# A change to a kernel

A Trainium2 kernel in raw Bass for eight cores. Each change is traced through the code before it is run; then its result is given, and at the end why.

## The inputs

From the reference program:

~~~python
D_MODEL = 1024
BATCH = 4
SEQ = 4096
DEPTH = 1
DEC_BATCH = 16
DEC_SEQ = 32
CHUNK = 64
GLA_HEADS = 4
GLA_DK = 128
GLA_DV = 256
GLA_KEY = GLA_HEADS * GLA_DK
GLA_VAL = GLA_HEADS * GLA_DV
GLA_RANK = 16
GLA_TAU = 16.0
CONV_DIM = D_MODEL
CONV_W = 3
D_FF = -(-8 * D_MODEL // (3 * 256)) * 256
N_MOD = 6
EPS = 1e-6
IN_SIZES = (GLA_KEY, GLA_KEY, GLA_VAL, GLA_VAL, GLA_RANK, CONV_DIM, CONV_DIM, CONV_DIM, D_MODEL, D_MODEL)
IN_DIM = sum(IN_SIZES)
def setup_inputs(seed: int = 0) -> dict:
    key = jax.random.key(seed)
    ks = jax.random.split(key, 24)
    f32 = jnp.float32
    D = D_MODEL
    def nrm(k, shape, scale):
        return jax.random.normal(k, shape, f32) * scale
    return {
        'x_prompt': nrm(ks[0], (BATCH, SEQ, D), 1.0),
        'x_sample': nrm(ks[1], (DEC_BATCH, DEC_SEQ, D), 1.0),
        'c_prompt': nrm(ks[2], (BATCH, D), 1.0),
        'c_sample': nrm(ks[3], (DEC_BATCH, D), 1.0),
        'state_gla': nrm(ks[4], (DEPTH, DEC_BATCH, GLA_HEADS, GLA_DK, GLA_DV), 0.5),
        'cache_conv': nrm(ks[5], (DEPTH, DEC_BATCH, CONV_W - 1, CONV_DIM), 1.0),
        'w_mod': nrm(ks[6], (DEPTH, D, N_MOD * D), 0.5 * D ** -0.5),
        'b_mod': nrm(ks[7], (DEPTH, N_MOD * D), 0.02),
        'norm1_g': 1.0 + nrm(ks[8], (DEPTH, D), 0.02),
        'w_in': nrm(ks[9], (DEPTH, D, IN_DIM), D ** -0.5),
        'w_alpha': nrm(ks[10], (DEPTH, GLA_RANK, GLA_KEY), GLA_RANK ** -0.5),
        'b_alpha': nrm(ks[11], (DEPTH, GLA_KEY), 0.02),
        'gla_norm_g': 1.0 + nrm(ks[12], (DEPTH, GLA_DV), 0.02),
        'w_gla_out': nrm(ks[13], (DEPTH, GLA_VAL, D), GLA_VAL ** -0.5),
        'conv_w': nrm(ks[14], (DEPTH, CONV_W, CONV_DIM), CONV_W ** -0.5),
        'conv_b': nrm(ks[15], (DEPTH, CONV_DIM), 0.02),
        'w_conv_out': nrm(ks[16], (DEPTH, CONV_DIM, D), CONV_DIM ** -0.5),
        'w_o': nrm(ks[17], (DEPTH, D, D), D ** -0.5),
        'norm2_g': 1.0 + nrm(ks[18], (DEPTH, D), 0.02),
        'w_ffn_in': nrm(ks[19], (DEPTH, D, 2 * D_FF), D ** -0.5),
        'w_ffn_out': nrm(ks[20], (DEPTH, D_FF, D), D_FF ** -0.5),
        'norm_f_g': 1.0 + nrm(ks[21], (D,), 0.02),
    }
~~~

## The kernel

This version passes the check below. Parts that the changes do not touch are left out, as marked.

~~~python
# ... lines 1 to 3 stand in the diff
import concourse.mybir as mybir
from concourse.bass_utils import run_bass_kernel_spmd
F32 = mybir.dt.float32
BF16 = mybir.dt.bfloat16
AF = mybir.ActivationFunctionType
ALU = mybir.AluOpType
AX = mybir.AxisListType
D = 1024
KT = 8
IN_DIM = 8208
DFF = 2816
NH = 4
EPS = 1e-6
O_Q, O_K, O_V, O_G, O_A, O_CB, O_CC, O_CH, O_GA, O_GB = 0, 512, 1024, 2048, 3072, 3088, 4112, 5136, 6160, 7184
# ... lines 18 to 21 left out
TM = 2112
TX = 2114
GRP = [(0, 512), (512, 384), (896, 384), (1280, 384), (1664, 448)]
NG = 5
GTILES = [[0, 1, 2, 3], [4, 5, 6], [7, 8, 9], [10, 11, 12], [13, 14, 15, 16]]
TGRP = [g for g in range(NG) for _ in GTILES[g]]
NPB = 4
FM_PARTS = [("q", 4), ("k", 4), ("cb", 8), ("cc", 8), ("ch", 8), ("ga", 8), ("gb", 8), ("go", 8), ("co", 8), ("f1", 44), ("md", 32)]
FM_OFF = {}
_o = 0
for _n, _c in FM_PARTS:
    FM_OFF[_n] = _o
    _o += _c
N_FM = _o
class Reg:
    __slots__ = ("name", "lw", "rd", "ov")
    def __init__(self, name):
        self.name = name
        self.lw = None
        self.rd = []
        self.ov = []
def overlap(a, b):
    a.ov.append(b)
    b.ov.append(a)
class Op:
    __slots__ = ("eng", "fn", "deps", "signal", "count", "dma", "dsem", "dval", "idx", "tag", "pos")
# ... lines 48 to 53 left out
        self.dma = dma
        self.dsem = None
        self.dval = 0
class Prog:
# ... lines 58 to 64 left out
    def op(self, eng, fn, reads=(), writes=(), dma=False, pe_acc=False):
# ... lines 66 to 116 left out
    def emit(self, nc, es, final_wait_eng="sp"):
        sems = {e: es.enter_context(nc.semaphore("s_" + e)) for e in self.ENGS}
        dsems = {e: [es.enter_context(nc.semaphore("d_%s%d" % (e, i))) for i in range(self.NDMA[e])]
# ... lines 120 to 164 left out
def build():
# ... lines 166 to 172 left out
    xp = din("xp", (NPB * 512, D))
# ... lines 174 to 178 left out
    wfm_d = din("wfm", (N_FM, 128, KT * 128))
    wa_d = din("wa", (128, KT * 16))
    w_mod = din("w_mod", (D, 6 * D))
    w_in = din("w_in", (D, IN_DIM))
    w_alpha = din("w_alpha", (16, 512))
# ... lines 184 to 195 left out
    cp_o = dout("cp", (2, D))
    ss_o = dout("ss", (2, NH, 128, 256))
    cs_o = dout("cs", (4, D))
    es = ExitStack()
    with es:
        def sb(name, shape, dt=F32):
            return es.enter_context(nc.sbuf_tensor("sb_" + name, list(shape), dt))
        NW = 13
        wring = sb("wring", (128, NW, 1024), BF16)
        wregs = [Reg("w%d" % i) for i in range(NW)]
        held = set()
        wctr = [0]
        A0 = 0
        C0 = KT * TX * 2
        B0 = 17 * 4096
        D0 = B0 + KT * TM * 2
# ... lines 212 to 215 left out
        def view(off, nbytes, dt=BF16):
            v = arena[:, off // 2:(off + nbytes) // 2]
            return v if dt == BF16 else v.bitcast(F32)
        def mreg(name, ranges, grp_):
            r = Reg(name)
            regions.append((r, ranges, grp_))
            return r
# ... lines 223 to 226 left out
        hT = view(A0, KT * TX * 2).rearrange("p (k t) -> p k t", k=KT)
        r_hT = fm_regs("hT", A0, KT, TX, GRP, "hT")
        r_hTh = mreg("hTh", [(A0 + (k * TX + TM) * 2, A0 + (k * TX + TX) * 2) for k in range(KT)], "hT")
# ... lines 230 to 246 left out
        actT = view(D0, 11 * TM * 2).rearrange("p (k t) -> p k t", k=11)
        r_act = fm_regs("act", D0, 11, TM, GRP, "act")
        def ring(name, off, nbytes, n, grp_, dt=BF16):
            vs, rs = [], []
            for i in range(n):
                vs.append(view(off + i * nbytes, nbytes, dt))
# ... lines 253 to 272 stand in the diff
            kdP.append(view(o_, 4096).rearrange("p (h t) -> p h t", h=NH))
            r_kdP.append([mreg("kdP%d_%d" % (i, h), [(o_ + h * 1024, o_ + (h + 1) * 1024)], "pre") for h in range(NH)])
        bcP, r_bcP = [], []
        for i in range(2):
# ... lines 277 to 283 stand in the diff
        bcM, r_bcM = ring("bcM", D0, TM * 4, 2, "gate", F32)
        aT = view(D0 + 40960, TM * 2)
        r_aT = [mreg("aT%d" % i, [(D0 + 40960 + c0 * 2, D0 + 40960 + (c0 + n) * 2)], "gate") for i, (c0, n) in enumerate([(i * 512, 512) for i in range(4)] + [(TP, 64)])]
        gsg, r_gsg = ring("gsg", D0, 2048, 17, "gsg")
        gB1 = view(D0 + 34816, 8192, F32).rearrange("p (a d) -> p a d", a=2)
        r_gB1 = [mreg("gB1_%d" % i, [(D0 + 34816 + i * 4096, D0 + 34816 + (i + 1) * 4096)], "gB1") for i in range(2)]
# ... lines 290 to 297 stand in the diff
        vtm, r_vtm = ring("vtm", U0 + 4096, 2048, 2, "gla")
        ojunk = view(U0 + 14336, 2048)
        r_ojunk = [mreg("ojunk%d" % h, [(U0 + 14336 + h * 512, U0 + 14336 + (h + 1) * 512)], "gla") for h in range(NH)]
        grow = view(U0, 8192, F32).rearrange("p (a d) -> p a d", a=2)
        r_grow = [mreg("grow%d" % i, [(U0 + i * 4096, U0 + (i + 1) * 4096)], "grow") for i in range(2)]
        ubr, r_ubr = ring("ubr", U0 + 8192, 2056, 2, "conv", F32)
        NU4 = 2 + GRP[4][1] - 64 + 34 * 2
# ... lines 305 to 310 stand in the diff
        r_gB2 = [mreg("gB2_%d" % i, [(U0 + 8192 + i * 4096, U0 + 8192 + (i + 1) * 4096)], "late") for i in range(2)]
        for ia in range(len(regions)):
            ra, rga, ga_ = regions[ia]
            for ib in range(ia + 1, len(regions)):
                rb, rgb, gb_ = regions[ib]
                if ga_ != gb_ and any(l1 < h2 and l2 < h1 for (l1, h1) in rga for (l2, h2) in rgb):
                    overlap(ra, rb)
        wa = sb("wa", (128, KT, 16), BF16); r_wa = Reg("wa")
        walpha = sb("walpha", (16, 512), BF16); r_walpha = Reg("walpha")
# ... lines 320 to 327 left out
        cTf = sb("cTf", (128, KT, 3)); r_cTf = Reg("cTf")
        cTb = sb("cTb", (128, KT, 3), BF16); r_cTb = Reg("cTb")
        modT = sb("modT", (128, 4, KT, 3)); r_modT = [Reg("modT%d" % i) for i in range(4)]
        consts = sb("consts", (128, 4)); r_consts = Reg("consts")
        onesb = sb("onesb", (128, 1), BF16); r_onesb = Reg("onesb")
        nbal = sb("nbal", (128, 4)); r_nbal = Reg("nbal")
# ... lines 334 to 340 stand in the diff
        rstdo = sb("rstdo", (128, 2, 4)); r_rstdo = [Reg("rstdo%d" % i) for i in range(2)]
        prevS = sb("prevS", (128, KT, 4)); r_prevS = Reg("prevS")
        ulastS = sb("ulastS", (128, KT, 4)); r_ulastS = Reg("ulastS")
        ulastP = sb("ulastP", (128, KT, 2)); r_ulastP = Reg("ulastP")
        aTp = sb("aTp", (16, 2, 512), BF16); r_aTp = [Reg("aTp%d" % i) for i in range(2)]
        NT4 = 4
        tmpB = sb("tmpB", (128, NT4, 512)); r_tmpB = [Reg("tmpB%d" % i) for i in range(NT4)]
        psum = es.enter_context(nc.psum_tensor("psum", [128, 8, 512], F32))
        r_ps = [Reg("ps%d" % i) for i in range(8)]
        ps_ctr = [0]
        def newbank():
            i = ps_ctr[0] % 8
            ps_ctr[0] += 1
            return i
# ... lines 355 to 360 left out
        def psf(b):
            return psum[:, b, :]
        def psf2(b):
            return psum[:, b:b + 2, :].rearrange("p a b -> p (a b)")
        def psb(b):
            return psum[:, b, :].bitcast(BF16)
        sel = sb("sel", (3, 2, 128)); r_sel = Reg("sel")
        ctr = {}
        def rot(name, n):
            i = ctr.get(name, 0) % n
            ctr[name] = ctr.get(name, 0) + 1
            return i
        def dma(eng, out, in_, reads, writes):
            return P.op(eng, lambda e: e.dma_start(out=out, in_=in_), reads=reads, writes=writes, dma=True)
        def act(out, in_, func, reads, writes, bias=None, scale=None, accum_out=None):
            kw = {}
            if bias is not None:
                kw["bias"] = bias
            if scale is not None:
                kw["scale"] = scale
            if accum_out is not None:
                kw["accum_out"] = accum_out
            return P.op("act", lambda e: e.activation(out=out, in_=in_, func=func, **kw), reads=reads, writes=writes)
        def tt(out, in0, in1, op, reads, writes, eng="dve"):
            return P.op(eng, lambda e: e.tensor_tensor(out=out, in0=in0, in1=in1, op=op), reads=reads, writes=writes)
        def ts(out, in0, s1, s2, op0, op1, reads, writes, eng="dve"):
            if s2 is None:
                return P.op(eng, lambda e: e.tensor_scalar(out=out, in0=in0, scalar1=s1, scalar2=None, op0=op0), reads=reads, writes=writes)
            return P.op(eng, lambda e: e.tensor_scalar(out=out, in0=in0, scalar1=s1, scalar2=s2, op0=op0, op1=op1), reads=reads, writes=writes)
        def stt(out, in0, scalar, in1, op0, op1, reads, writes, eng="dve"):
            return P.op(eng, lambda e: e.scalar_tensor_tensor(out=out, in0=in0, scalar=scalar, in1=in1, op0=op0, op1=op1), reads=reads, writes=writes)
        def cp(out, in_, reads, writes, eng="dve"):
            return P.op(eng, lambda e: e.tensor_copy(out=out, in_=in_), reads=reads, writes=writes)
        def mm(out, lhsT, rhs, start, stop, reads, writes):
            return P.op("pe", lambda e: e.matmul(out, lhsT=lhsT, rhs=rhs, start=start, stop=stop), reads=reads, writes=writes)
        def tr(out, in_, ident, reads, writes):
            return P.op("pe", lambda e: e.transpose(out=out, in_=in_, identity=ident), reads=reads, writes=writes)
        class W:
# ... lines 399 to 401 left out
            def lhs(self, k):
                return wring[:, self.s, k * 128:(k + 1) * 128]
            def row(self, c0, n):
                return wring[:, self.s, c0:c0 + n]
        def wslot():
            while True:
                s = wctr[0] % NW
# ... lines 409 to 417 stand in the diff
            dma("pool", wring[:, s, :], src, reads=[], writes=[wregs[s]])
            return W(s)
        def run(g):
            for _ in g:
                pass
        def interleave(*gens):
# ... lines 424 to 430 left out
        def merge(gens):
            lists = [g for g in gens if g is not None]
            while lists:
                for g in list(lists):
                    try:
                        next(g)
                    except StopIteration:
                        lists.remove(g)
        def spread(gens):
            todo = [[g, n, 0] for g, n in gens]
            while todo:
                e = min(todo, key=lambda x: (x[2] + 0.5) / x[1])
                try:
                    next(e[0])
                    e[2] += 1
                except StopIteration:
                    todo.remove(e)
        def chain(*gens):
            for g in gens:
                yield from g
# ... lines 451 to 460 left out
        cp(cTb[:], cTf[:], [r_cTf], [r_cTb])
        ts(nbal[:], vecs[:, V_BAL:V_BAL + 4], -1.0, None, ALU.mult, None, [r_vecs], [r_nbal])
        cp(identb[:], identf[:], [r_identf], [r_identb])
        def setup_late():
            dma("sp", rmask[:], rmask_d[:, :], [], [r_rmask])
            dma("sp", maskT[:], maskT_d[:, :], [], [r_maskT])
# ... lines 467 to 474 stand in the diff
                    u = wfm("md", pi * 8 + kk)
                    b = bank()
                    for k in range(KT):
# ... lines 478 to 483 stand in the diff
                    for s_ in range(3):
                        stt(modT[:, mi, :, s_], modT[:, mi, :, s_], 1.0, vecs[:, voff:voff + 8], ALU.add, ALU.mult,
                            [r_modT[mi], r_vecs], [r_modT[mi]])
        def mod_tm_gen():
            cp(sel[0:3, 0, :], identf[0:3, 0:1].broadcast_to([3, 128]), [r_identf], [r_sel])
            cp(sel[0:3, 1, 0:32], identf[0:3, 1:2].broadcast_to([3, 32]), [r_identf], [r_sel])
            cp(sel[0:3, 1, 32:64], identf[0:3, 2:3].broadcast_to([3, 32]), [r_identf], [r_sel])
            for six, gB, r_gB, bo in ((2, gB1, r_gB1, 0), (5, gB2, r_gB2, D)):
# ... lines 492 to 497 left out
                for hf in range(2):
                    tt(grow[0:3, 0, hf * 512:(hf + 1) * 512], psf(6 + hf)[0:3, :], grow[0:3, 1, hf * 512:(hf + 1) * 512], ALU.add, [r_ps[6 + hf], r_grow[1]], [r_grow[0]])
                yield
                for ty in range(2):
                    R = 128 if ty == 0 else 64
                    for hf in range(2):
                        b = 6 + hf
# ... lines 505 to 510 stand in the diff
            n = len(tiles)
# ... lines 512 to 519 stand in the diff
            yield
            for j, (xi, xo, R) in enumerate(srcs):
                act(xnP[xo][0:R, :], xin[xi][0:R, :], AF.Square, [r_xin[xi]], [r_xnP[xo], r_ssq[gi]], accum_out=ssq[0:R, gi * 4 + j:gi * 4 + j + 1])
                yield
            act(rstd[:, c0:c1], ssq[:, c0:c1], AF.Ln, [r_ssq[gi], r_consts], [r_rstd[gi]], scale=1.0 / D, bias=consts[:, 0:1])
            act(rstd[:, c0:c1], rstd[:, c0:c1], AF.Exp, [r_rstd[gi]], [r_rstd[gi]], scale=-0.5)
            yield
            for j, (xi, xo, R) in enumerate(srcs):
                ts(xnP[xo][0:R, :], xin[xi][0:R, :], rstd[0:R, c0 + j:c0 + j + 1], None, ALU.mult, None, [r_xin[xi], r_rstd[gi]], [r_xnP[xo]])
                if j % 2 == 1:
                    yield
        def norm_b(i, dst, dregs, col0):
# ... lines 532 to 534 left out
            for kp in range(4):
# ... lines 536 to 543 left out
                for kk in range(2):
                    k = kp * 2 + kk
                    runs = [(0, np_, 0)]
                    if ns:
                        runs += [(np_, 32, 1), (np_ + 32, 32, 2)]
                    for (c, n, seq) in runs:
# ... lines 550 to 556 stand in the diff
                yield
        def norm_t(i):
            if i < NPB:
                return norm_b(i, hTp[i % 3], r_hTp[i % 3], 0)
            g = i - NPB
# ... lines 562 to 568 stand in the diff
            st = pb % 2
            b = newbank()
            for k in range(KT):
                mm(psf(b)[0:16, :], wa[:, k, :], hTp[pb % 3][:, k, :], k == 0, k == KT - 1, [r_wa, r_hTp[pb % 3][k]], [r_ps[b]])
            cp(aTp[:, st, :], psf(b)[0:16, :], [r_ps[b]], [r_aTp[st]])
            yield
            for h in range(NH):
                ti = rot("tmpB", NT4)
                b = newbank()
                mm(psf(b), walpha[:, h * 128:(h + 1) * 128], aTp[:, st, :], True, True, [r_walpha, r_aTp[st]], [r_ps[b]])
                act(tmpB[:, ti, :], psf(b), AF.Exp, [r_ps[b], r_nbal], [r_tmpB[ti]], scale=-1.0, bias=nbal[:, h:h + 1])
                act(tmpB[:, ti, :], tmpB[:, ti, :], AF.Ln, [r_tmpB[ti], r_consts], [r_tmpB[ti]], bias=consts[:, 1:2])
                P.op("dve", lambda e, h=h, ti=ti: e.tensor_tensor_scan(out=bcP[st][:, h, :], data0=consts[:, 1:2].broadcast_to([128, 512]), data1=tmpB[:, ti, :],
# ... lines 582 to 589 stand in the diff
            for h in range(NH):
                b = newbank()
                for k in range(KT):
                    mm(psf(b), wk[h].lhs(k), hTp[pb % 3][:, k, :], k == 0, k == KT - 1, [wk[h].reg, r_hTp[pb % 3][k]], [r_ps[b]])
                ti = rot("tmpB", NT4)
# ... lines 595 to 636 stand in the diff
                    tr(psb(b)[:, k * 128:(k + 1) * 128], Gbf[h][:, k * 128:(k + 1) * 128], identb[:, :], [r_Gbf[h], r_identb], [r_ps[b]])
                tt(GT[:, :, h * 128:(h + 1) * 128], psb(b).rearrange("p (k d) -> p k d", k=KT), modT[:, 1, :, 0:1].broadcast_to([128, KT, 128]), ALU.mult,
                   [r_ps[b], r_modT[1]], [r_GT])
                yield
            b = newbank()
            ti = rot("tmpB", NT4)
# ... lines 643 to 658 left out
        def gate_a():
            for gi_, (c0, n) in enumerate(GRP):
                b = newbank()
                for k in range(KT):
                    mm(psf(b)[0:16, 0:n], wa[:, k, :], hT[:, k, c0:c0 + n], k == 0, k == KT - 1, [r_wa, r_hT[k][gi_]], [r_ps[b]])
                rg = [r_aT[i] for i, (a0, an) in enumerate(GG) if a0 < c0 + n and c0 < a0 + an]
                cp(aT[0:16, c0:c0 + n], psf(b)[0:16, 0:n], [r_ps[b]], rg)
                yield
        def gate_h(h):
            bi = h % 2
            for i, (c0, n) in enumerate(GG):
                ti = rot("tmpB", NT4)
                b = newbank()
                mm(psf(b)[:, 0:n], walpha[:, h * 128:(h + 1) * 128], aT[0:16, c0:c0 + n], True, True, [r_walpha, r_aT[i]], [r_ps[b]])
                act(tmpB[:, ti, 0:n], psf(b)[:, 0:n], AF.Exp, [r_ps[b], r_nbal], [r_tmpB[ti]], scale=-1.0, bias=nbal[:, h:h + 1])
                act(tmpB[:, ti, 0:n], tmpB[:, ti, 0:n], AF.Ln, [r_tmpB[ti], r_consts], [r_tmpB[ti]], bias=consts[:, 1:2])
                m0 = 0 if n == 512 else 512
                P.op("dve", lambda e, c0=c0, n=n, m0=m0, ti=ti: e.tensor_tensor_scan(out=bcM[bi][:, c0:c0 + n], data0=rmask[:, m0:m0 + n], data1=tmpB[:, ti, 0:n],
                                                                                     initial=0.0, op0=ALU.mult, op1=ALU.add),
                     reads=[r_rmask, r_tmpB[ti]], writes=[r_bcM[bi]])
                yield
            act(eb[:, h, 0:16], bcM[bi][:, 127:TP:128], AF.Exp, [r_bcM[bi]], [r_eb[h]], scale=-1.0 / 16)
            act(eb[:, h, 16:18], bcM[bi][:, TP + 31:TM:32], AF.Exp, [r_bcM[bi]], [r_eb[h]], scale=-1.0 / 16)
        def qk_h(h, wq, wk):
            bi = h % 2
            for w_, OUT, r_OUT, is_q in ((wq, qdT, r_qd, True), (wk, kdT, r_kd, False)):
                for gi_, (c0, n) in enumerate(GRP):
# ... lines 686 to 688 left out
                    ti = rot("tmpB", NT4)
# ... lines 690 to 697 left out
        def g_gen(wg):
            for t in range(17):
                c0, R = tile_cols(t)
                g_ = TGRP[t]
                for hf in range(2):
# ... lines 703 to 705 left out
                    ti = rot("tmpB", NT4)
# ... lines 707 to 711 left out
        def mbank():
            return [2, 3, 6, 7][rot("mbank", 4)]
        def gla_V(t, wv, hf):
            c0, R = tile_cols(t)
            g_ = TGRP[t]
            if hf == 0:
                gst[t]["vi"] = rot("vtm", 2)
            vi = gst[t]["vi"]
            b = mbank()
            for k in range(KT):
                mm(psf(b)[0:R, :], hT[:, k, c0:c0 + R], wv[k].row(hf * 512, 512), k == 0, k == KT - 1, [r_hT[k][g_], wv[k].reg], [r_ps[b]])
# ... lines 723 to 729 stand in the diff
            gst[t] = {"si": si}
            bA, bB = 4, 5
            for h in range(NH):
                mm(psf(bA)[0:R, h * R:(h + 1) * R], kdT[:, h, c0:c0 + R], qdT[:, h, c0:c0 + R], True, True, [r_kd[h][t], r_qd[h][t]], [r_ps[bA]])
            for h in range(NH):
                tr(psb(bB)[0:R, h * 128:(h + 1) * 128], kdT[:, h, c0:c0 + R], identb[:, :], [r_kd[h][t], r_identb], [r_ps[bB]])
            mk, r_mk = (maskT, r_maskT) if R == 128 else (maskS, r_maskS)
# ... lines 737 to 749 stand in the diff
            gst[t]["ob"] = [0, 1]
            for h in range(NH):
                bo = gst[t]["ob"][h // 2]
                ob = psf(bo)[:, (h % 2) * 256:(h % 2 + 1) * 256]
                mm(ob[0:R, :], sTm[si][0:R, h * R:(h + 1) * R], vtm[vi][0:R, h * 256:(h + 1) * 256], True, False, [r_sTm[si], r_vtm[vi]], [r_ps[bo]])
                if t < NPT:
                    mm(ob[0:R, :], qdT[:, h, c0:c0 + R], Sbf[:, h, :], False, True, [r_qd[h][t], r_Sbf[h]], [r_ps[bo]])
                else:
                    for s in range(2):
                        mm(ob[32 * s:32 * s + 32, :], qdT[:, h, c0 + 32 * s:c0 + 32 * s + 32], Sbfs[:, s, h, :], False, True,
                           [r_qd[h][t], r_Sbfs[s]], [r_ps[bo]])
        def gla_U(t):
            for h in range(NH):
                pv = psf(4 + h // 2)[:, (h % 2) * 256:(h % 2 + 1) * 256]
                if t == 0:
# ... lines 765 to 775 stand in the diff
            so = rot("so", 2)
            gst[t]["so"] = so
            for h in range(NH):
                if t < NPT - 1:
                    act(Sbf[:, h, :], S32[:, h, :], AF.Copy, [r_S32[h], r_eb[h]], [r_Sbf[h]], scale=eb[:, h, t:t + 1])
# ... lines 781 to 803 left out
        def gla_gen(wv):
# ... lines 805 to 808 left out
            for step in range(n + 3):
# ... lines 810 to 815 left out
                if a is not None:
                    gla_V(a, wv, 0)
                    yield
                    gla_V(a, wv, 1)
                    yield
                if b is not None:
# ... lines 822 to 829 stand in the diff
                        gla_U(b)
                    if d is not None:
                        gla_C(d)
                    yield
                    yield from gla_N(b)
# ... lines 835 to 839 left out
        def conv_gen(bank):
            n4 = GRP[4][1] - 64
            Us = ub4[:, 2 + n4:NU4].rearrange("p (s t) -> p s t", s=2)
            for c in range(KT):
# ... lines 844 to 897 left out
                for g in range(4):
                    cu(g)
                    cx, r_cx = taps(g)
                    yield
                    cv(g, cx, r_cx)
                    if g == 3:
                        cx, r_cx = taps(4)
# ... lines 905 to 919 stand in the diff
                for g, (c0, n) in enumerate(GRP):
                    prev = None
                    for i in range(2):
                        wg_, wy = ws[2 * i], ws[2 * i + 1]
                        bg = bank()
                        for k in range(KT):
                            mm(psf(bg)[:, 0:n], wg_.lhs(k), hT[:, k, c0:c0 + n], k == 0, k == KT - 1, [wg_.reg, r_hT[k][g]], [r_ps[bg]])
                        ti = rot("tmpB", NT4)
# ... lines 928 to 944 left out
        def wo_gen(wo, filler):
            xv = [xnb_[0], xnb_[1]] + [tmpB[:, i, :].bitcast(BF16) for i in range(2)]
            xg = [r_xnb[0], r_xnb[1], r_tmpB[0], r_tmpB[1]]
            st = {}
# ... lines 949 to 960 left out
            def stats(t):
# ... lines 962 to 964 left out
                xi = rot("xnb4", 4)
# ... lines 966 to 969 left out
            def scale(t):
                R = tile_cols(t)[1]
                xi, gi = st[t]
                ts(xv[xi][0:R, :], xres[0:R, t, :], rstd[0:R, gi * 4:gi * 4 + 1], None, ALU.mult, None, r_xres[t] + [r_rstd[gi]], [xg[xi]])
            def post(t):
                c0, R = tile_cols(t)
                g_ = TGRP[t]
                xi, gi = st[t]
                for (k0, nk, on_act) in ((0, 4, True), (4, 2, True), (6, 2, False)):
# ... lines 979 to 982 left out
                    for kk in range(nk):
                        k = k0 + kk
                        for (co, nn, seq) in ([(0, 128, 0)] if R == 128 else [(0, 32, 1), (32, 32, 2)]):
                            o_ = h2T[:, k, c0 + co:c0 + co + nn]
# ... lines 987 to 1004 left out
        def ffn1_gen(part):
            for j in range(11):
                jj = part * 11 + j
                w1, w2 = wfm("f1", jj), wfm("f1", 22 + jj)
                for g, (c0, n) in enumerate(GRP):
# ... lines 1010 to 1012 left out
                    ti = rot("tmpB", NT4)
# ... lines 1014 to 1019 left out
        def ffn2_gen(part):
# ... lines 1021 to 1026 left out
            st = {}
# ... lines 1028 to 1032 left out
            for t in range(17):
# ... lines 1034 to 1046 left out
                if part == 1:
                    gi = rot("ssq", 4)
                    sc = gi * 4
                    st[t] = gi
                    xi = rot("xnb", 2)
                    act(xnb_[xi][0:R, :], xres[0:R, t, :], AF.Square, r_xres[t], [r_xnb[xi], r_ssq[gi]], accum_out=ssq[0:R, sc:sc + 1])
                    act(rstd[0:R, sc:sc + 1], ssq[0:R, sc:sc + 1], AF.Ln, [r_ssq[gi], r_consts], [r_rstd[gi]], scale=1.0 / D, bias=consts[0:R, 0:1])
                    act(rstd[0:R, sc:sc + 1], rstd[0:R, sc:sc + 1], AF.Exp, [r_rstd[gi]], [r_rstd[gi]], scale=-0.5)
                yield
# ... lines 1056 to 1097 stand in the diff
            else:
                interleave(qk_h(h, wq[h], wk[h]), pre_final_a())
            if h + 2 < NH:
                wq.append(wfm("q", h + 2))
# ... lines 1102 to 1128 stand in the diff
        wo = [wrow(w_o[k * 128:(k + 1) * 128, :]) for k in range(KT)]
        f1 = ffn1_gen(0)
        run(wo_gen(wo, f1))
        run(f1)
        run(ffn2_gen(0))
        run(ffn1_gen(1))
# ... lines 1135 to 1142 left out
def prepare_inputs(ncores, x_prompt, x_sample, c_prompt, c_sample, state_gla, cache_conv, w_mod, b_mod, norm1_g,
# ... lines 1144 to 1170 left out
    parts = []
# ... lines 1172 to 1183 left out
    wfm = np.ascontiguousarray(np.concatenate(parts, axis=0))
    wa = np.ascontiguousarray(wi[:, O_A:O_A + 16].reshape(KT, 128, 16).transpose(1, 0, 2).reshape(128, KT * 16))
# ... lines 1186 to 1188 left out
    for c in range(ncores):
        sq, hf = c // 2, c % 2
# ... lines 1191 to 1202 left out
def assemble(ncores, res):
# ... lines 1204 to 1212 left out
    for c in range(ncores):
        r = res[c]
        sq, hf = c // 2, c % 2
# ... lines 1216 to 1232 left out
~~~

## The check

Each version is built for the chip and then run in the instruction-level simulator with its race detector on. The run must end, and the outputs must be finite and agree with the reference within bounds. A version can fail by a data race, a semaphore race, a deadlock, NaN or inf, wrong values, a read of memory that it has not written, or a refusal by the build. The simulator fills memory that was never written with NaN and refuses most reads of bytes that still belong to an earlier tile.

## Change 1, to the kernel above

~~~diff
--- before.py
+++ after.py
@@ -1,3 +1,4 @@
+import itertools
 import numpy as np
 from contextlib import ExitStack
 import concourse.bass as bass
@@ -253,20 +254,17 @@
                 rs.append(mreg("%s%d" % (name, i), [(off + i * nbytes, off + (i + 1) * nbytes)], grp_))
             return vs, rs
         xnP, r_xnP = ring("xnP", B0, 2048, 16, "pre")
-        for o_, n_ in ((C0, 3), (C0 + 30720, 1)):
+        for o_, n_ in ((C0, 3), (C0 + 30720, 2), (D0 + 16384, 2), (D0 + 37888, 4)):
             xa, xb = ring("xnQ%d" % o_, o_, 2048, n_, "pre")
             xnP, r_xnP = xnP + xa, r_xnP + xb
-        NXN = 20
         hTp, r_hTp = [], []
-        for i in range(3):
-            o_ = D0 + 21504 + i * 8192
-            hTp.append(view(o_, 8192).rearrange("p (k t) -> p k t", k=KT))
-            r_hTp.append([mreg("hTp%d_%d" % (i, k), [(o_ + k * 1024, o_ + (k + 1) * 1024)], "pre") for k in range(KT)])
+        for c_ in (1536, 512, 1024):
+            hTp.append(hT[:, :, c_:c_ + 512])
+            r_hTp.append([mreg("hTp%d_%d" % (c_, k), [(A0 + (k * TX + c_) * 2, A0 + (k * TX + c_ + 512) * 2)], "pre") for k in range(KT)])
         S32 = view(D0 + 34816, 4096, F32).rearrange("p (h v) -> p h v", h=NH)
         r_S32 = [mreg("S32_%d" % h, [(D0 + 34816 + h * 1024, D0 + 34816 + (h + 1) * 1024)], "gla") for h in range(NH)]
         Sbf = view(D0 + 38912, 2048).rearrange("p (h v) -> p h v", h=NH)
         r_Sbf = [mreg("Sbf_%d" % h, [(D0 + 38912 + h * 512, D0 + 38912 + (h + 1) * 512)], "gla") for h in range(NH)]
-        G32, r_G32 = ring("G32", C0 + 6144, 4096, NH, "pre", F32)
         kdP, r_kdP = [], []
         for i in range(2):
             o_ = C0 + 22528 + i * 4096
@@ -277,7 +275,7 @@
             o_ = D0 + i * 8192
             bcP.append(view(o_, 8192, F32).rearrange("p (h t) -> p h t", h=NH))
             r_bcP.append([mreg("bcP%d_%d" % (i, h), [(o_ + h * 2048, o_ + (h + 1) * 2048)], "pre") for h in range(NH)])
-        kdtmP, r_kdtmP = ring("kdtmP", D0 + 16384, 1024, 5, "pre")
+        kdtmP, r_kdtmP = ring("kdtmP", C0 + 6144, 1024, 16, "pre")
         GT = view(C0 + 6144, 8192).rearrange("p (k d) -> p k d", k=KT)
         r_GT = mreg("GT", [(C0 + 6144, C0 + 6144 + 8192)], "fin")
         Gbf, r_Gbf = ring("Gbf", C0 + 22528, 2048, NH, "fin")
@@ -290,8 +288,6 @@
         Sbfs = view(C0 + 17408, 4096).rearrange("p (s h v) -> p s h v", s=2, h=NH)
         r_Sbfs = [mreg("Sbfs%d" % s, [(C0 + 17408 + s * 2048, C0 + 17408 + (s + 1) * 2048)], "gla") for s in range(2)]
         s0s, r_s0s = ring("s0s", C0 + 21504, 4096, 2, "gla", F32)
-        Xs = view(C0 + 29696, 4096, F32)
-        r_X = mreg("X", [(C0 + 29696, C0 + 33792)], "gla")
         sTm, r_sTm = ring("sTm", D0 + 40960, 1024, 2, "gla")
         kdtm, r_kdtm = ring("kdtm", D0 + 43008, 1024, 2, "gla")
         ogb, r_ogb = ring("ogb", U0, 2048, 2, "gla")
@@ -305,6 +301,13 @@
         ub4 = view(U0 + 12304, NU4 * 4, F32)
         r_ub4 = mreg("ub4", [(U0 + 12304, U0 + 12304 + NU4 * 4)], "conv")
         xin, r_xin = ring("xin", U0, 4096, 4, "xin", F32)
+        xin2, r_xin2 = ring("xinB", D0 + 21504, 4096, 4, "xin", F32)
+        xin, r_xin = xin + xin2, r_xin + r_xin2
+        for s_ in (9, 11, 0):
+            xin.append(wring[:, s_:s_ + 2, :].rearrange("p a b -> p (a b)").bitcast(F32))
+            r_xin.append(Reg("xinW%d" % s_))
+            overlap(r_xin[-1], wregs[s_])
+            overlap(r_xin[-1], wregs[s_ + 1])
         xnb_, r_xnb = ring("xnb", U0, 2048, 2, "late")
         tmpA, r_tmpA = ring("tmpA", U0 + 4096, 2048, 2, "late", F32)
         gB2 = view(U0 + 8192, 8192, F32).rearrange("p (a d) -> p a d", a=2)
@@ -334,7 +337,6 @@
         ssq = sb("ssq", (128, 16)); r_ssq = [Reg("ssq%d" % i) for i in range(4)]
         rstd = sb("rstd", (128, 16)); r_rstd = [Reg("rstd%d" % i) for i in range(4)]
         nbP = sb("nbP", (128, 2, 4)); r_nbP = [Reg("nbP%d" % i) for i in range(2)]
-        deP = sb("deP", (128, 2, 4)); r_deP = [Reg("deP%d" % i) for i in range(2)]
         ksum = sb("ksum", (128, 4)); r_ksum = Reg("ksum")
         eb = sb("eb", (128, NH, 18)); r_eb = [Reg("eb%d" % h) for h in range(NH)]
         ssqo = sb("ssqo", (128, 2, 4)); r_ssqo = [Reg("ssqo%d" % i) for i in range(2)]
@@ -409,9 +411,9 @@
                 wctr[0] += 1
                 if s not in held:
                     return s
-        def wfm(part, i):
+        def wfm(part, i, after=()):
             s = wslot()
-            dma("pool", wring[:, s, :], wfm_d[FM_OFF[part] + i], reads=[], writes=[wregs[s]])
+            dma("pool", wring[:, s, :], wfm_d[FM_OFF[part] + i], reads=after, writes=[wregs[s]])
             return W(s)
         def wrow(src):
             s = wslot()
@@ -467,8 +469,7 @@
             dma("sp", maskS[:], maskS_d[:, :], [], [r_maskS])
             dma("sp", flag[:], flag_d[:, :], [], [r_flag])
             dma("sp", gn[:], gn_d[:, :], [], [r_gn])
-            dma("pool", wa[:], wa_d.rearrange("p (k c) -> p k c", c=16), [], [r_wa])
-            dma("pool", walpha[:], w_alpha[:, :], [], [r_walpha])
+        mdregs = []
         def mod_fm_gen(parts, bank=newbank):
             for (pi, six, mi) in parts:
                 for kk in range(8):
@@ -478,6 +479,7 @@
                         mm(psf(b)[:, 0:3], u.lhs(k), cTb[:, k, :], k == 0, k == KT - 1, [u.reg, r_cTb], [r_ps[b]])
                     col = V_BMOD + six * 8 + kk
                     ts(modT[:, mi, kk, :], psf(b)[:, 0:3], vecs[:, col:col + 1], None, ALU.add, None, [r_ps[b], r_vecs], [r_modT[mi]])
+                    mdregs.append(u.reg)
                     yield
                 if mi in (1, 3):
                     voff = V_N1 if mi == 1 else V_N2
@@ -505,6 +507,7 @@
                         mm(psf(b)[0:R, :], sel[0:3, ty, 0:R], grow[0:3, 0, hf * 512:(hf + 1) * 512], True, True, [r_sel, r_grow[0]], [r_ps[b]])
                         act(gB[0:R, ty, hf * 512:(hf + 1) * 512], psf(b)[0:R, :], AF.Copy, [r_ps[b]], [r_gB[ty]])
                     yield
+        xlast = [0]
         def norm_a(i, after=[]):
             tiles = blk_tiles(i)
             gi = rot("ssq", 4)
@@ -512,8 +515,9 @@
             c0, c1 = gi * 4, gi * 4 + n
             srcs = []
             for j, (src, R) in enumerate(tiles):
-                xi = rot("xin", 4)
-                xo = rot("xnP", NXN)
+                xi = 8 + j if i == NPB + NG - 2 else rot("xin", 8)
+                xlast[0] = xi
+                xo = rot("xnP", 16) if i < NPB else 16 + rot("xnM", 11)
                 dma("sp", xin[xi][0:R, :], src, after, [r_xin[xi]])
                 srcs.append((xi, xo, R))
             xts[i] = [(xo, R) for (_, xo, R) in srcs]
@@ -550,7 +554,7 @@
                         o_ = dst[:, k, col0 + c:col0 + c + n]
                         i_ = psb(b)[:, kk * 512 + c:kk * 512 + c + n]
                         rr = [r_ps[b], r_modT[1], r_modT[0]]
-                        if kp % 2 == 0:
+                        if k in (0, 2, 5):
                             act(o_, i_, AF.Identity, rr, [dregs[k]], scale=modT[:, 1, k, seq:seq + 1], bias=modT[:, 0, k, seq:seq + 1])
                         else:
                             ts(o_, i_, modT[:, 1, k, seq:seq + 1], modT[:, 0, k, seq:seq + 1], ALU.mult, ALU.add, rr, [dregs[k]])
@@ -562,7 +566,7 @@
             return norm_b(i, hT, [r_hT[k][g] for k in range(KT)], GRP[g][0])
         def blk_tiles(i):
             if i < NPB:
-                return [(xp[(i * 4 + j) * 128:(i * 4 + j + 1) * 128, :], 128) for j in range(4)]
+                return [(xp[((NPB - 1 - i) * 4 + j) * 128:((NPB - 1 - i) * 4 + j + 1) * 128, :], 128) for j in range(4)]
             return [(xm[t * 128:(t + 1) * 128, :], 128) if t < NPT else (xs[:, :], 64) for t in GTILES[i - NPB]]
         xts = {}
         def pre_gate(pb):
@@ -582,8 +586,10 @@
                                                                         initial=0.0, op0=ALU.mult, op1=ALU.add),
                      reads=[r_consts, r_tmpB[ti]], writes=[r_bcP[st][h]])
                 yield
-            ts(nbP[:, st, :], bcP[st][:, :, 511], -1.0 / 16, None, ALU.mult, None, r_bcP[st], [r_nbP[st]])
-            act(deP[:, st, :], nbP[:, st, :], AF.Exp, [r_nbP[st]], [r_deP[st]])
+            if pb == 0:
+                ts(nbP[:, st, :], bcP[st][:, :, 511], -1.0 / 16, None, ALU.mult, None, r_bcP[st], [r_nbP[st]])
+            else:
+                stt(nbP[:, st, :], bcP[st][:, :, 511], -1.0 / 16, nbP[:, 1 - st, :], ALU.mult, ALU.add, r_bcP[st] + [r_nbP[1 - st]], [r_nbP[st]])
             yield
         def pre_keys(pb, wk):
             st = pb % 2
@@ -595,42 +601,35 @@
                 act(tmpB[:, ti, :], bcP[st][:, h, :], AF.Exp, [r_bcP[st][h], r_nbP[st]], [r_tmpB[ti]], scale=1.0 / 16, bias=nbP[:, st, h:h + 1])
                 tt(kdP[st][:, h, :], psf(b), tmpB[:, ti, :], ALU.mult, [r_ps[b], r_tmpB[ti]], [r_kdP[st][h]])
                 yield
-        def pre_state(pb):
+        def pre_ktm(pb):
             st = pb % 2
-            kts = []
             for t in range(4):
-                ki = rot("kdtmP", 5)
-                kts.append(ki)
+                ki = pb * 4 + t
                 b = newbank()
                 for h in range(NH):
                     tr(psb(b)[:, h * 128:(h + 1) * 128], kdP[st][:, h, t * 128:(t + 1) * 128], identb[:, :], [r_kdP[st][h], r_identb], [r_ps[b]])
-                act(kdtmP[ki], psb(b)[:, 0:512], AF.Copy, [r_ps[b]], [r_kdtmP[ki]])
-                if t % 2 == 1:
-                    yield
-            bk = newbank()
-            for h in range(NH):
-                for t in range(4):
-                    mm(psf(bk)[:, h:h + 1], kdtmP[kts[t]][:, h * 128:(h + 1) * 128], onesb[:, :], t == 0, t == 3, [r_kdtmP[kts[t]], r_onesb], [r_ps[bk]])
-            if pb == 0:
-                cp(ksum[:], psf(bk)[:, 0:4], [r_ps[bk]], [r_ksum])
-            else:
-                tt(ksum[:], ksum[:], deP[:, st, :], ALU.mult, [r_ksum, r_deP[st]], [r_ksum])
-                tt(ksum[:], psf(bk)[:, 0:4], ksum[:], ALU.add, [r_ps[bk], r_ksum], [r_ksum])
+                cp(kdtmP[ki], psb(b)[:, 0:512], [r_ps[b]], [r_kdtmP[ki]])
+                yield
+        def pre_state():
+            NT = NPB * 4
+            xs_ = [xts[j // 4][j % 4][0] for j in range(NT)]
             for h in range(NH):
                 b = newpair()
                 for hf in range(2):
-                    for t in range(4):
-                        xo = xts[pb][t][0]
-                        mm(psf(b + hf), kdtmP[kts[t]][:, h * 128:(h + 1) * 128], xnP[xo][:, hf * 512:(hf + 1) * 512], t == 0, t == 3,
-                           [r_kdtmP[kts[t]], r_xnP[xo]], [r_ps[b + hf]])
-                if pb == 0:
-                    cp(G32[h], psf2(b), [r_ps[b], r_ps[b + 1]], [r_G32[h]])
-                else:
-                    stt(G32[h], G32[h], deP[:, st, h:h + 1], psf2(b), ALU.mult, ALU.add, [r_G32[h], r_deP[st], r_ps[b], r_ps[b + 1]], [r_G32[h]])
-                yield
+                    for j in range(NT):
+                        mm(psf(b + hf), kdtmP[j][:, h * 128:(h + 1) * 128], xnP[xs_[j]][:, hf * 512:(hf + 1) * 512], j == 0, j == NT - 1,
+                           [r_kdtmP[j], r_xnP[xs_[j]]], [r_ps[b + hf]])
+                        if j % 8 == 7:
+                            yield
+                    (act(Gbf[h][:, hf * 512:(hf + 1) * 512], psf(b + hf), AF.Copy, [r_ps[b + hf]], [r_Gbf[h]]) if hf else
+                     cp(Gbf[h][:, hf * 512:(hf + 1) * 512], psf(b + hf), [r_ps[b + hf]], [r_Gbf[h]]))
+            b = newbank()
+            for h in range(NH):
+                for j in range(NT):
+                    mm(psf(b)[:, h:h + 1], kdtmP[j][:, h * 128:(h + 1) * 128], onesb[:, :], j == 0, j == NT - 1, [r_kdtmP[j], r_onesb], [r_ps[b]])
+            cp(ksum[:], psf(b)[:, 0:4], [r_ps[b]], [r_ksum])
+            yield
         def pre_final_a():
-            for h in range(NH):
-                act(Gbf[h], G32[h], AF.Copy, [r_G32[h]], [r_Gbf[h]])
             for h in range(NH):
                 b = newbank()
                 for k in range(KT):
@@ -723,7 +722,7 @@
             if hf == 0:
                 act(vtm[vi][0:R, 0:512], psf(b)[0:R, :], AF.Copy, [r_ps[b]], [r_vtm[vi]])
             else:
-                cp(vtm[vi][0:R, 512:1024], psf(b)[0:R, :], [r_ps[b]], [r_vtm[vi]])
+                act(vtm[vi][0:R, 512:1024], psf(b)[0:R, :], AF.Copy, [r_ps[b]], [r_vtm[vi]])
         def gla_A(t):
             c0, R = tile_cols(t)
             si = rot("sm", 2)
@@ -737,13 +736,13 @@
             tt(sTm[si][0:R, 0:NH * R].rearrange("p (h i) -> p h i", h=NH), psf(bA)[0:R, 0:NH * R].rearrange("p (h i) -> p h i", h=NH),
                mk[0:R, 0:R].unsqueeze(1).broadcast_to([R, NH, R]), ALU.mult, [r_ps[bA], r_mk], [r_sTm[si]])
             act(kdtm[si][0:R, :], psb(bB)[0:R, 0:512], AF.Copy, [r_ps[bB]], [r_kdtm[si]])
-        def gla_S(t, s):
+        def gla_S(t, s, bks=(4, 5)):
             R = tile_cols(t)[1]
             vi, si = gst[t]["vi"], gst[t]["si"]
             p0, p1 = (0, R) if s is None else (32 * s, 32 * s + 32)
             for h in range(NH):
-                mm(psf(4 + h // 2)[:, (h % 2) * 256:(h % 2 + 1) * 256], kdtm[si][p0:p1, h * 128:(h + 1) * 128], vtm[vi][p0:p1, h * 256:(h + 1) * 256], True, True,
-                   [r_kdtm[si], r_vtm[vi]], [r_ps[4 + h // 2]])
+                mm(psf(bks[h // 2])[:, (h % 2) * 256:(h % 2 + 1) * 256], kdtm[si][p0:p1, h * 128:(h + 1) * 128], vtm[vi][p0:p1, h * 256:(h + 1) * 256], True, True,
+                   [r_kdtm[si], r_vtm[vi]], [r_ps[bks[h // 2]]])
         def gla_O(t):
             c0, R = tile_cols(t)
             vi, si = gst[t]["vi"], gst[t]["si"]
@@ -765,11 +764,10 @@
                     tt(S32[:, h, :], S32[:, h, :], pv, ALU.add, [r_S32[h], r_ps[4 + h // 2]], [r_S32[h]])
                 else:
                     stt(S32[:, h, :], S32[:, h, :], eb[:, h, t - 1:t], pv, ALU.mult, ALU.add, [r_S32[h], r_eb[h], r_ps[4 + h // 2]], [r_S32[h]])
-        def gla_X(s):
-            X3 = Xs.rearrange("p (h v) -> p h v", h=NH)
-            tt(Xs, psum[:, 4:6, :].rearrange("p a b -> p (a b)"), s0s[s], ALU.add, [r_ps[4], r_ps[5], r_s0s[s]], [r_X])
-            for h in range(NH):
-                act(s0s[s][:, h * 256:(h + 1) * 256], X3[:, h, :], AF.Copy, [r_X, r_eb[h]], [r_s0s[s]], scale=eb[:, h, 16 + s:17 + s])
+        def gla_X(s, bks):
+            for h in range(NH):
+                stt(s0s[s][:, h * 256:(h + 1) * 256], psf(bks[h // 2])[:, (h % 2) * 256:(h % 2 + 1) * 256], eb[:, h, 16 + s:17 + s], s0s[s][:, h * 256:(h + 1) * 256],
+                    ALU.mult, ALU.add, [r_ps[bks[h // 2]], r_eb[h], r_s0s[s]], [r_s0s[s]])
             dma("sp", ss_o[s].rearrange("h p v -> p h v"), s0s[s].rearrange("p (h v) -> p h v", h=NH), [r_s0s[s]], [])
         def gla_N(t):
             R = tile_cols(t)[1]
@@ -822,8 +820,9 @@
                     if b == NPT:
                         gla_O(b)
                         for s in range(2):
-                            gla_S(b, s)
-                            gla_X(s)
+                            bks = (4, 5) if s == 0 else (mbank(), mbank())
+                            gla_S(b, s, bks)
+                            gla_X(s, bks)
                     else:
                         gla_S(b, None)
                         gla_O(b)
@@ -905,15 +904,16 @@
                     yield
                 cv(4, cx, r_cx)
                 yield
-        def cache_out(src, nrow, regs_src, dst):
+        def cache_out(src, nrow, regs_src, dst, bank):
             for half in range(2):
-                b = newbank()
+                b = bank()
                 for cc_ in range(4):
                     c = half * 4 + cc_
                     tr(psf(b)[0:nrow, cc_ * 128:(cc_ + 1) * 128], src[:, c, :], identf[:, :], [regs_src, r_identf], [r_ps[b]])
                 ti = rot("tmpB", NT4)
                 cp(tmpB[0:nrow, ti, :], psf(b)[0:nrow, :], [r_ps[b]], [r_tmpB[ti]])
                 dma("sp", dst[:, half * 512:(half + 1) * 512], tmpB[0:nrow, ti, :], [r_tmpB[ti]], [])
+                yield
         def y_gen(bank):
             for c in range(KT):
                 ws = [wfm("ga", c), wfm("go", c), wfm("gb", c), wfm("co", c)]
@@ -1056,42 +1056,55 @@
             if part == 1:
                 final(16)
         run(norm_a(0))
-        setup_late()
+        dma("pool", wa[:], wa_d.rearrange("p (k c) -> p k c", c=16), [], [r_wa])
+        dma("pool", walpha[:], w_alpha[:, :], [], [r_walpha])
         run(mod_fm_gen([(0, 0, 0), (1, 1, 1)]))
         wk = []
         for h in range(NH):
             u = wfm("k", h)
             held.add(u.s)
             wk.append(u)
-        na1 = norm_a(1, [r_modT[0]])
-        next(na1)
+        NBK = NPB + NG
+        nas = [None] * NBK
+        def begin(i):
+            if i < NBK and nas[i] is None:
+                nas[i] = norm_a(i, ldafter[0])
+                next(nas[i])
+                ldafter[0] = [r_xin[xlast[0]]]
+        ldafter = [[mdregs[11]]]
+        begin(1)
+        begin(2)
         run(norm_t(0))
-        spread([(na1, 8), (pre_gate(0), 6)])
-        NBK = NPB + NG
-        for s_ in range(-1, NBK - 1):
+        cp(hT[:, :, TM:TX], hTp[0][:, :, 510:512], r_hTp[0], [r_hTh])
+        spread([(pre_gate(0), 6), (nas[1], 7)])
+        state = pre_state()
+        spread([(norm_t(1), 4), (pre_keys(0, wk), 4), (nas[2], 7)])
+        for s_ in range(0, NBK - 2):
             parts = []
+            begin(s_ + 3)
+            begin(s_ + 4)
+            parts.append((norm_t(s_ + 2), 4))
             if s_ + 3 < NBK:
-                parts.append((norm_a(s_ + 3), 8))
-            if s_ + 2 < NBK:
-                parts.append((norm_t(s_ + 2), 4))
-            if 0 <= s_ < NPB:
+                parts.append((nas[s_ + 3], 7))
+            if 0 < s_ < NPB:
                 parts.append((pre_keys(s_, wk), 4))
-            if 0 < s_ + 1 < NPB:
+            if s_ + 1 < NPB:
                 parts.append((pre_gate(s_ + 1), 6))
             if 0 <= s_ - 1 < NPB:
-                parts.append((pre_state(s_ - 1), 6))
+                parts.append((pre_ktm(s_ - 1), 4))
+            if s_ >= NPB + 1:
+                parts.append((itertools.islice(state, 5), 5))
             spread(parts)
-            if s_ == NPB - 1:
-                cp(hT[:, :, TM:TX], hTp[(NPB - 1) % 3][:, :, 510:512], r_hTp[(NPB - 1) % 3], [r_hTh])
+        setup_late()
         b = newbank()
-        ti = rot("xin", 4)
+        ti = rot("xin", 8)
         dma("sp", xin[ti][0:4, :], cc0_d[:, :], [], [r_xin[ti]])
         for c in range(KT):
             tr(psf(b)[:, c * 4:(c + 1) * 4], xin[ti][0:4, c * 128:(c + 1) * 128], identf[0:4, 0:4], [r_xin[ti], r_identf], [r_ps[b]])
         cp(prevS[:], psf(b)[:, 0:KT * 4].rearrange("p (c f) -> p c f", f=4), [r_ps[b]], [r_prevS])
-        run(gate_a())
-        run(gate_h(0))
-        wq = [wfm("q", h) for h in range(2)]
+        spread([(gate_a(), 5), (itertools.islice(state, 3), 3)])
+        spread([(gate_h(0), 5), (state, 4)])
+        wq = [wfm("q", h, [r_hT[0][1]]) for h in range(2)]
         for h in range(NH):
             if h + 1 < NH:
                 interleave(qk_h(h, wq[h], wk[h]), gate_h(h + 1))
@@ -1102,27 +1115,32 @@
         held.clear()
         for s in range(2):
             dma("sp", s0s[s].rearrange("p (h v) -> p h v", h=NH), s0_d[s].rearrange("h p v -> p h v"), [], [r_s0s[s]])
+        for s in range(2):
+            cp(Sbfs[:, s, :, :], s0s[s].rearrange("p (h v) -> p h v", h=NH), [r_s0s[s]], [r_Sbfs[s]])
+            for h in range(NH):
+                act(s0s[s][:, h * 256:(h + 1) * 256], s0s[s][:, h * 256:(h + 1) * 256], AF.Copy, [r_s0s[s], r_eb[h]], [r_s0s[s]], scale=eb[:, h, 16 + s:17 + s])
         wg = [wrow(w_in[k * 128:(k + 1) * 128, O_G:O_G + D]) for k in range(KT)]
         run(g_gen(wg))
+        conv = conv_gen(mbank)
+        next(conv)
         wv = []
         for k in range(KT):
             u = wrow(w_in[k * 128:(k + 1) * 128, O_V:O_V + D])
             held.add(u.s)
             wv.append(u)
+        next(conv)
+        next(conv)
+        next(conv)
+        next(conv)
         run(pre_final_b(wv))
-        for s in range(2):
-            cp(Sbfs[:, s, :, :], s0s[s].rearrange("p (h v) -> p h v", h=NH), [r_s0s[s]], [r_Sbfs[s]])
-        conv = conv_gen(mbank)
         gla = gla_gen(wv)
-        spread([(gla, 114), (conv, 80)])
+        spread([(gla, 114), (conv, 75)])
         held.clear()
         for h in range(NH):
             dma("sp", sp_o[h, :, :], S32[:, h, :], [r_S32[h]], [])
-        cache_out(ulastS, 4, r_ulastS, cs_o)
-        cache_out(ulastP, 2, r_ulastP, cp_o)
         def ybank():
             return rot("ybank", 6)
-        merge([y_gen(ybank), chain(mod_tm_gen(), mod_fm_gen([(2, 3, 2), (3, 4, 3)], ybank))])
+        merge([y_gen(ybank), chain(mod_tm_gen(), cache_out(ulastS, 4, r_ulastS, cs_o, ybank), cache_out(ulastP, 2, r_ulastP, cp_o, ybank), mod_fm_gen([(2, 3, 2), (3, 4, 3)], ybank))])
         for t in range(17):
             R = 128 if t < NPT else 64
             dma("sp", xres[0:R, t, :], x_src(t), [], r_xres[t])
~~~

### Trace

1. The diff, in order.
- `itertools` import.
- `xnP` grows to 27 slots, and `NXN` and `G32` go.
- `hTp` becomes windows of `hT` at columns 1536, 512 and 1024.
- `kdtmP` becomes 16 slots at C0+6144. `Xs` and `deP` go.
- `xin` grows to 11 slots: 4 at U0, 4 at D0+21504, and 3 over `wring` slots 9-10, 11-12 and 0-1.
- `wfm` gains `after`; the `wa` and `walpha` loads move ahead of the rest of `setup_late`, which moves after the loop; `mdregs` is new.
- `norm_a` takes new slot rules, and `norm_b` a new engine split.
- Prefix blocks go in reverse order, with a cumulative `nbP`.
- `pre_ktm` and one long `pre_state` replace the per-block state.
- `gla_V` copies on ACT; `gla_S` and `gla_X` take banks, and the state is pre-scaled by `eb`.
- `cache_out` is a generator; the driver is rescheduled; `conv` is started early.

2. Space inside the arena. C0=33824 and B0=69632. From C0: `xnP` 16-18 to +6144, `kdtmP` to +22528, `kdP` to +30720, `xnP` 19-20 to +34816, which is 68640, below B0. `xnP` 0-15 end at B0+32768, below D0=103424. From D0: `bcP` to 16384, `xnP` 21-22 to 20480, `xinB` 21504-37888, `xnP` 23-26 to 46080. `actT` already reaches D0+46464 and must coexist with the "late" U0 buffers. Regions within group "pre" get no `overlap`, but none of these intersect. Total 16+3+2+2+4=27=16+11.

3. Are the `hTp` windows overwritten while live? norm_t(0..3) write 1536, 512, 1024, 1536. Block 0 is read by gate(0), keys(0) and the `hTh` copy, all traced before the loop; norm_t(3) comes at s_=1. `norm_t(4)` at s_=2 writes columns 0-511, outside all windows. norm_t(5), s_=3, writes 512-895: block 1's last reader was keys(1) at s_=1. norm_t(6), s_=4, writes 896-1279: block 2 ended at s_=2. norm_t(7), s_=5, writes 1280-1663 and touches block 3's window; keys(3) ran at s_=3. The groups "pre" and "hT" differ, so the address overlap is registered too.

4. `xin` slots. Blocks 0-6 take 0-3, 4-7, 0-3, 4-7, 0-3, 4-6, then 7,0,1. Block 7 takes 8,9,10; block 8 takes 2-5. At s_=0, begin(3) and begin(4) reuse 4-7 and 0-3; nas[1] and nas[2] were exhausted by the earlier spreads. begin(6) at s_=2 reuses 7,0,1 after nas[3] and nas[4] ended. begin(8) at s_=4 reuses 2-5 after nas[4] and nas[5]. `cc0` gets slot 6. No early overwrite. From `begin(2)` on, `ldafter` reads only the last slot of the previous block, always distinct from the new slots.

5. Can an input tile in `wring` hit live weights? Sixteen modulation weights take slots 0-12,0-2; `wk` holds 3-6; `wq` then takes 7,8. Block 7's data sits in 9-12,0,1 and nothing takes those before its use. Each new Reg is overlapped with both wregs. Two 2048-byte slots give 1024 fp32, the tile width.

6. `xnP` for main tiles: block 4 takes 16-19, 5: 20-22, 6: 23-25, 7: 26,16,17, 8: 18-21. Block 7's data are written at s_=4, after norm_t(4) at s_=2; block 8's at s_=5, after norm_t(5) at s_=3. Slots 0-15 stay for `pre_state`, indexed by `xts[j // 4][j % 4]`, matching `ki = pb * 4 + t`.

7. Arithmetic. Old: state = state·exp(−total/16) + block. New: nbP for block pb adds the totals of all later-in-time blocks, since `NPB - 1 - i` visits them backwards. Keys scale by exp(bc/16 + nbP), so the plain sum is equal. gate(s+1) writes the other `nbP` half and reads the one keys(s) reads. `kdP`: ktm(1) reads half 1 while keys(2) writes half 0. The last ktm is at s_=4, the first state step at s_=5, so `Gbf` over `kdP` is safe. The conv history `hTp[0][:, :, 510:512]` is the end of the true last block.

8. `pre_state` leaves accumulation groups open across yields while others call `newbank`, 8 banks in rotation. By the Trainium skill's PSUM page, another `first_mm` in the bank would ruin the sum. Can the rotation come round? It yields four times per head; calls 1-5 at s_=5, 6-10 at s_=6, 11-13 beside `gate_a`, 14-17 beside `gate_h(0)`. Head 2 is widest: pair taken at call 9 (key .7). Afterwards come one norm_t step (.875), the `prevS` bank, then gate_a .1, call 11, gate .3, gate .5 on the tie, call 12, gate .7, and call 13 evacuates b+1. That is six foreign allocations, b+2 to b+7. Bank b is evacuated at call 11, after three. b+1 would be the eighth allocation, so it survives.

9. Head 3: pair at call 13, then gate_a .9 and gate_h .1,.3,.5,.7 before call 17: five. Head 1: three norm_t steps between calls 5 and 9. Head 0: at most four. `islice` stops without an extra pull, and the last spread exhausts the generator. The count assumes one bank per norm_t step, as `kk*512` in one bf16 bank shows.

10. `ksum`: four columns in one bank, each group finished before the next begins; clearing bits leaves data. `onesb` is untouched. `rmask` and `flag` now load after the loop; the printed `rmask` reader `gate_h` is later, while readers of `flag` are in unprinted lines after it or later.

11. `gate_a` writes `aT` over `xnP` 24-26 and `bcM` reaches D0+16896 over `xnP` 21; all norm_t reads have ended. `GT` at C0+6144 overwrites `kdtmP` only in `pre_final_a`, after `pre_state`.

12. Sample state: `Sbfs` is copied from `s0s` before the ACT scaling, and the Regs order both. Then s0·eb + U·eb equals the old (s0+U)·eb. The `stt` has one PSUM tensor input. `Gbf` lies under `s0s` but was consumed by `pre_final_a`; `GT` ends at C0+14336, below `Sbfs` at 17408. Banks for s=1 come from `mbank` and are drained with no yield between.

13. Early `conv`. Three weight slots plus eight held `wv` is 11 of 13, so the wv loads do not wrap onto conv's first weights if only cb, cc, ch are taken. Five yields out of ten per channel remain in channel 0. Where conv writes, and whether `cx` or a bank is pending across `pre_final_b`, stands in left-out lines; the printed tail gives nine yields per channel after a likely opening one, so the fifth would fall after a `cv`. The same gap hides the order of the sample tile against conv's later channels. No fault is shown.

14. `cache_out` in `merge` takes one `tmpB` slot per step and one `ybank`, consumed at once; `y_gen`'s `prev` has three other slots before reuse. Its inner yields are not printed. `ulastS` and `ulastP` are separate tensors, final by then.

15. Forecast. The riskiest new access is the open `pre_state` bank pair, and `if j % 8 == 7` with the spread weights keeps it to six foreign banks. The buffer reuses close by program order. The remaining doubt is conv's early start over unprinted lines. A pass is expected.

Verdict before the run: it passes the check (chance of passing: 80 in 100).

### Result

The version failed with a data race.

~~~text
PsumBankConflict: PSUM bank conflict (core 0): DVE READ(psum) and the earlier Activation READ(psum) both use PSUM bank 0, partitions 0-31, and nothing orders them: the earlier instruction is Activation instruction #7 and engine DVE is only synchronized with Activation instructions through #6.
Prior Instruction I-8898 : ACT Activation out=[dt.bfloat16@sb_arena_set+1536:[[83136, 128], [1, 512]]] in=[dt.bfloat16@psum_set:[[8192, 128], [1, 512]], dt.float32@sb_modT_set:[[96, 128], [1, 1]], dt.float32@sb_modT_set+24:[[96, 128], [1, 1]], 0] func=ActivationFunctionType.Identity  update:S[s_act]++1
Current Instruction I-11210 : DVE TensorScalarPtr out=[dt.bfloat16@sb_arena_set+3650:[[83136, 128], [1, 512]]] in=[dt.bfloat16@psum_set+512:[[8192, 128], [1, 512]], dt.float32@sb_modT_set+27:[[96, 128], [1, 1]], dt.float32@sb_modT_set+3:[[96, 128], [1, 1]]] op0=AluOpType.mult reverse0=False op1=AluOpType.add reverse1=False apply_transpose=False is_tensor_scalar_addr=False is_scalar_tensor_tensor=False is_tensor_tensor_scan=False negate_second_output=False  update:S[s_dve]++1
~~~

## Trying a fix

The message names two readers of PSUM bank 0 that nothing orders. The earlier is the ACT Identity: output offset 1536, `modT` offsets 0 and 24, so k=0 in the window at column 1536. The current one is the DVE `tensor_scalar`: output 3650 = 2114 + 1536, `modT` 27 and 3, PSUM +512, so k=1. In `norm_b` the pair k = 2·kp + kk shares bank `b`. `if k in (0, 2, 5)` splits the pairs 0/1, 2/3 and 4/5 between ACT and DVE; both only read `r_ps[b]`, so neither waits. The old `kp % 2 == 0` kept each bank on one engine. A repair can choose by `kp`. `kp == 0` keeps most evacuations on DVE, as the change intended, without serialising two engines. The other printed splits, as in `pre_state`, use separate banks.

~~~diff
--- before.py
+++ after.py
@@ -555,5 +555,5 @@
                         i_ = psb(b)[:, kk * 512 + c:kk * 512 + c + n]
                         rr = [r_ps[b], r_modT[1], r_modT[0]]
-                        if k in (0, 2, 5):
+                        if kp == 0:
                             act(o_, i_, AF.Identity, rr, [dregs[k]], scale=modT[:, 1, k, seq:seq + 1], bias=modT[:, 0, k, seq:seq + 1])
                         else:
~~~

Each `norm_b` bank now has a single reading engine: ACT for k=0 and k=1, DVE for k=2 to 7. The next matmul or transpose in that bank still waits through `r_ps[b]`. The patch adds no buffer, bank or new sharing, and both engines apply the same scale and bias. The remaining risk is a second fault that the stop in block 0 hid, chiefly in the early `conv` steps over left-out lines or the long `pre_state` groups. A pass is likely. Chance of passing: 80 in 100.

The patched version passed the check.

The run confirms that one reading engine per `norm_b` bank removes the fault, and that no second fault stops the check. It tests one schedule in the simulator; the patched version was not run on a chip. The patch cures the fault without adding order. It gives up the exact split: ACT drains two values of k instead of three, and DVE six instead of five. How `P.op` orders accesses stands in left-out lines; that two reads of `r_ps[b]` do not wait for each other is borne out by the message.

## Why change 1 failed

The deciding rule is about the bank, not the address: ScalarE and VectorE need an order between them even when both only read one PSUM bank in one 32-partition quadrant. Before the change, `kp % 2 == 0` made that order unnecessary by giving each bank to one engine; `r_ps[b]` under reads alone did not.

On a chip, the Trainium skill's PSUM page reports such a pair, disjoint columns included, as `PSUM_COLLISION` with wrong data when the reads overlap in time. Whether these two meet in time on a chip was not measured.

The trace in hindsight. Step 1 listed "a new engine split" in `norm_b`, and no later step visited it. Step 9 even noted "one bank per norm_t step, as `kk*512` in one bf16 bank shows", but used it only to count allocations. Setting the new list of k against `k = kp * 2 + kk` would have shown a mixed drain for kp 0, 1 and 2. Step 12 cited the PSUM input limit without applying the bank rule for two readers.

Step 8's bank count covers accumulation flags and rotation, not which engines read a bank. Step 15 is the false step: it named the open `pre_state` pair as the riskiest new access and conv's early start as the remaining doubt, and it expected a pass while the engine split was unchecked. The patched version kept both of those and passed, so neither hid a fault that this check finds.

To carry over. When a change redistributes PSUM drains between ScalarE and VectorE, map every index back to its bank and check that two engines never access one bank and quadrant without an ordering, since two reads can collide as well.
